# A change to a kernel

A Trainium2 kernel in raw Bass. Each change is traced through the code before it is run; then its result is given, and at the end why.

## The inputs

From the reference program:

~~~python
D_MODEL = 1024
BATCH = 1
SEQ = 1024
DEPTH = 2
GRID_W = 64
CTX_LEN = 256
BRANCH = 256
MIX_WIDTH = 4 * BRANCH
CONV_K = 3
ATT_HEADS = 4
ATT_KV_HEADS = 2
HEAD_DIM = 64
ROPE_THETA = 10000.0
Q_BLOCK = 128
HG_HEADS = 4
HG_DK = BRANCH // HG_HEADS
HG_DV = BRANCH // HG_HEADS
HG_CHUNK = 64
FN_GROUPS = 4
FN_DIM = BRANCH // FN_GROUPS
EPS = 1e-6
IN_SPLITS = (256, 256, 256, 256,
             256, 128, 128, 256,
             256, 256, 256, 256, 256,
             256, 256)
IN_COLS = 3584
DEPTH_2 = 1
N_ATTN_HEADS = 16
QK_NOPE_DIM = 64
QK_ROPE_DIM = 32
V_HEAD_DIM = 64
Q_LORA_RANK = 384
KV_LORA_RANK = 256
ATTN_SCALE = (QK_NOPE_DIM + QK_ROPE_DIM) ** -0.5
N_SSD_HEADS = 16
SSD_HEAD_DIM = 64
SSD_GROUPS = 2
HEADS_PER_GROUP = N_SSD_HEADS // SSD_GROUPS
SSD_STATE = 128
SSD_CONV = 5
SSD_CHUNK = 128
D_INNER = N_SSD_HEADS * SSD_HEAD_DIM
GN = SSD_GROUPS * SSD_STATE
XBC_WIDTH = D_INNER + 2 * GN
ATTN_WIDTH = N_ATTN_HEADS * V_HEAD_DIM
D_FF = 2816
FFN_CONV = 3
def setup_inputs(seed=0):
    out = dict(first_inputs(seed))
    for name, value in second_inputs(seed + 1).items():
        if name != "x":
            out[name + "_2"] = value
    return out
def setup_inputs(seed=0):
    import zlib
    import numpy as np
    out = dict(_drawn_inputs(seed))
    spreads = {}
    factors = {'ctx': 8.0,
     'c_ctx': 6.066,
     'q_norm_g': 8.0,
     'k_norm_g': 8.0,
     'hgrn_lb': 5.538,
     'hgrn_norm_g': 3.657,
     'ctx_2': 3.024,
     'q_norm_2': 8.0,
     'ssd_conv_b_2': 5.704,
     'ssd_d_2': 7.409,
     'ffn_conv_b_2': 8.0}
    for name, (base, spread) in spreads.items():
        noise = np.random.default_rng([zlib.crc32(name.encode()), seed]).standard_normal(out[name].shape)
        drawn = base * np.exp(spread * noise) if base else spread * noise
        out[name] = __import__('jax').numpy.asarray(drawn.astype(out[name].dtype))
    for name, factor in factors.items():
        out[name] = (out[name] * factor).astype(out[name].dtype)
    return out
~~~

## The kernel

This version passes the check below. Parts that the changes do not touch are left out, as marked.

~~~python
import numpy as np
import concourse.bass as bass
import concourse.mybir as mybir
from contextlib import ExitStack
from concourse.alu_op_type import AluOpType as ALU
ACT = mybir.ActivationFunctionType
AX = mybir.AxisListType
F32 = mybir.dt.float32
U32 = mybir.dt.uint32
F32R = mybir.dt.float32r
P = 128
D = 1024
KD = D // P
CTX, LAT = 256, 1024
T = CTX + LAT
NT, CT_, = T // P, CTX // P
BR = 256
EPS = 1e-6
HD = 64
HALF = 512
ALL_BLOCKS = [(0, CTX), (CTX, HALF), (CTX + HALF, HALF)]
# ... lines 22 to 24 left out
QL, KVL, RD, NOPE = 384, 256, 32, 64
NH2 = 16
# ... lines 27 to 32 left out
A_W = 0
W_SLOTS, W_BYTES = 3, KD * HALF * 4
A_A = A_W + W_SLOTS * W_BYTES
# ... lines 36 to 38 left out
class K:
    def __init__(self, nc, dram, out):
        self.nc, self.d, self.out = nc, dram, out
        self.base = None
        self.n = 0
    def at(self, name, shape, offset, dt=F32):
        self.n += 1
        return self.nc.alloc_sbuf_tensor_at(f"{name}_{self.n}", shape, dt, offset=self.base + offset)
    def sems(self, *names):
        self.n += 1
        return [self.nc.alloc_semaphore(f"{n}_{self.n}") for n in names]
    def done(self, sems):
        self.nc.clear_and_free_semaphores(list(sems))
        self.nc.all_engine_barrier(sem_only=True)
class Layout:
    def __init__(self, k, offset, end):
        self.k, self.o, self.end = k, offset, end
# ... lines 56 to 63 left out
    def __init__(self, k, chunks, limit):
        self.k, self.chunks, self.limit = k, chunks, limit
        self.ring = [k.at(f"w{i}", [P, KD, HALF], A_W + i * W_BYTES) for i in range(W_SLOTS)]
        self.landed = [k.nc.alloc_semaphore(f"weights_landed{i}") for i in range(W_SLOTS)]
        self.products = k.nc.alloc_semaphore("products")
        self.count = 0
        self.end = {}
        self.loaded = 0
        self.taken = 0
# ... lines 73 to 78 left out
        _, kt, cols = self.chunks[c]
# ... lines 80 to 94 left out
    def cols(w, a, b, step=HALF):
# ... lines 96 to 134 left out
    nc, ws, ps = k.nc, k.ws, k.ps
# ... lines 136 to 138 left out
    load = {"act": 0, "dve": 0}
# ... lines 140 to 168 left out
        def _(sp):
            ws.load_until(sp, ws.taken)
# ... lines 171 to 190 left out
        def _(act):
            for g in groups:
                if g["by"] == "act":
                    dst = g["job"]["dst"](g["sub"], g["n"])
                    act.wait_ge(ws.products, g["ready"])
                    func = ACT.Silu if g["do"] == "silu" else ACT.Copy
                    act.activation(dst, g["out"], func).then_inc(evac_act, 1)
        @block.vector
        def _(dve):
            for g in groups:
                if g["by"] == "dve":
                    dst = g["job"]["dst"](g["sub"], g["n"])
                    dve.wait_ge(ws.products, g["ready"])
                    if g["do"] == "mul":
                        dve.tensor_tensor(dst, g["out"], dst, ALU.mult).then_inc(evac_dve, 1)
                    else:
                        dve.tensor_copy(dst, g["out"]).then_inc(evac_dve, 1)
    k.done(sems)
def modulation(k):
    nc, ws, ps, d = k.nc, k.ws, k.ps, k.d
    lay = Layout(k, A_A, A_R)
# ... lines 212 to 219 left out
        ws.end[c] = base + i + 1
# ... lines 221 to 232 left out
        def _(sp):
            for i, name in enumerate(("c", "c_ctx", "c_2", "c_ctx_2")):
                src = d[name] if len(d[name].shape) == 1 else d[name][0]
                sp.dma_start(cond[:, i, :], src.rearrange("(k p) -> p k", p=P)).then_inc(cond_in, 16)
            ws.load_until(sp, ws.taken)
        @block.gpsimd
        def _(pool):
            for i in range(n):
                if i >= 4:
                    pool.wait_ge(summed, i - 3)
                pool.dma_start(bias[i % 4][:, :], bias_of(i)).then_inc(bias_in[i % 4], 16)
        @block.scalar
        def _(act):
            act.wait_ge(cond_in, 64)
            act.activation(act_c[:, :, :], cond[:, :, :], ACT.Silu).then_inc(silu_done, 1)
            for i in range(n):
                act.wait_ge(summed, i + 1)
                act.dma_start(d["mod"][:, i * HALF:(i + 1) * HALF], res[i % 4][:, :]).then_inc(stored[i % 4], 16)
            for i in range(4):
                act.wait_ge(stored[i], 16 * ((n - i + 3) // 4))
# ... lines 253 to 265 left out
        def _(dve):
            for i in range(n):
                dve.wait_ge(ws.products, base + i + 1)
                dve.wait_ge(bias_in[i % 4], 16 * (i // 4 + 1))
                if i >= 4:
                    dve.wait_ge(stored[i % 4], 16 * (i // 4))
                dve.tensor_tensor(res[i % 4][:, :], ps[0:2, i % 8, :], bias[i % 4][:, :],
                                  ALU.add).then_inc(summed, 1)
    k.done(sems + bias_in + stored)
def normalize(k, tiles, xt, mod_cols, gain, lay, y=None, gates=None, post=None, pre=None,
              stored=None):
    nc, ps, d = k.nc, k.ps, k.d
# ... lines 278 to 288 left out
    cols = lay("mod_cols", [P, 2, 2, KD])
    gcol = lay("gain_col", [P, KD])
    sems = k.sems("rows_in", "cols_in", "squared", "rooted", "dve_chain", "scaled",
                  "transposed", "evac_act", "evac_dve", "gate_ready")
    (rows_in, cols_in, squared, rooted, chain, scaled, transposed, evac_act, evac_dve, gate_ready) = sems
    x_in = k.sems(*[f"x_in{i}" for i in range(NX)])
    sems = sems + x_in
    if stored is None:
        stored = k.sems(*[f"sum_stored{i}" for i in range(NX)])
        sems = sems + stored
# ... lines 299 to 315 left out
        def _(pool):
            if xt is not None:
                for s in streams if mod_cols else ():
                    for j in range(2):
                        o = mod_cols[j]
                        pool.dma_start(cols[:, s, j, :], d["mod"][s, o:o + D].rearrange("(k p) -> p k", p=P)
                                       ).then_inc(cols_in, 16)
                pool.dma_start(gcol[:, :], gain.rearrange("(k p) -> p k", p=P)).then_inc(cols_in, 16)
# ... lines 324 to 480 left out
    lay = Layout(k, A_C - 1024, A_C)
# ... lines 482 to 485 left out
        def _(sp):
            for j in range(3):
                sp.dma_start(taps[:, :, j], d["conv_w"][layer, j].rearrange("(c p) -> p c", p=P)).then_inc(taps_in, 16)
            k.ws.load_until(sp, k.ws.taken)
# ... lines 490 to 510 left out
def heads_prepare(k, layer, qkv, qt, kt, v, lay):
    nc, d, ps = k.nc, k.d, k.ps
    NH, NQ = 6, 4
# ... lines 514 to 522 left out
    with nc.Block() as block:
        @block.sync
        def _(sp):
            for h in range(NH):
                g = d["q_norm_g"] if h < NQ else d["k_norm_g"]
                sp.dma_start(gains[:, h, :], g[layer:layer + 1, :].to_broadcast([P, HD])).then_inc(tables_in, 16)
            sp.dma_start(cos[:, :, :], d["rope1"][0].rearrange("(t p) f -> p t f", p=P)).then_inc(tables_in, 16)
            sp.dma_start(sin[:, :, :], d["rope1"][1].rearrange("(t p) f -> p t f", p=P)).then_inc(tables_in, 16)
            k.ws.load_until(sp, k.ws.taken)
        @block.gpsimd
        def _(pool):
            for g in range(2):
                src = qkv[:, :, NH * HD + g * HD:NH * HD + (g + 1) * HD]
                pool.memset(v[:, :, g, HD:2 * HD], 1.0)
                pool.tensor_copy(v[:, :, g, 0:HD], src)
                pool.tensor_copy(v[:, :, g, 2 * HD:3 * HD], src)
        @block.vector
        def _(dve):
# ... lines 541 to 558 left out
            for t in range(NT):
                x = qkv[:, t, 0:NH * HD].rearrange("p (h e) -> p h e", h=NH)
                link(dve.tensor_tensor(x, x, stat[:, t, :].unsqueeze(2).to_broadcast([P, NH, HD]), ALU.mult))
                last = dve.tensor_tensor(x, x, gains[:, :, :], ALU.mult)
                if t >= CT_:
# ... lines 564 to 573 left out
                    last = dve.tensor_tensor(x2, o2, t2[:, :, :], ALU.add)
# ... lines 575 to 579 left out
        def _(act):
            act.wait_ge(mean_done, 1)
            act.activation(stat[:, :, :], stat[:, :, :], ACT.Sqrt).then_inc(rooted, 1)
            for t in range(NT):
                act.wait_ge(transposed, t + 1)
                act.copy(qt[0:HD, :, t * P:(t + 1) * P],
                         ps[0:HD, t % 2, :].rearrange("p (h c) -> p h c", h=NQ)).then_inc(q_out, 1)
        @block.tensor
        def _(pe):
            for t in range(NT):
                pe.wait_ge(turned, t + 1)
                if t >= 2:
                    pe.wait_ge(q_out, t - 1)
                    pe.wait_ge(k_out, t - 1)
                for h in range(NH):
                    o = ps[0:HD, t % 2, h * P:(h + 1) * P] if h < NQ else ps[0:HD, 4 + t % 2, (h - NQ) * P:(h - NQ + 1) * P]
# ... lines 596 to 602 stand in the diff
    kl = [lay(f"k_low{i}", [P, T], F32R) for i in range(2)]
    qh = [lay(f"q_high{i}", [P, HALF], F32R) for i in range(2)]
    ql = [lay(f"q_low{i}", [P, HALF], F32R) for i in range(2)]
    pt = [lay2(f"pt{i}", [P, HALF]) for i in range(NPT)]
    mx = [lay2(f"mx{i}", [P, 4]) for i in range(2)]
    rec = lay2("rec", [P, HALF])
    (k_high, k_low, q_high, q_low, s_ready, maxed, turned, row_high, row_set, st_ready, exped, pv_done, chain,
     normed) = sems = k.sems("k_high", "k_low", "q_high", "q_low", "row_scores", "row_maxed", "max_turned",
                             "max_row_high", "max_row_set", "scores", "probs", "pv", "dve_chain", "normed")
    U = len(units)
    q0, k0 = [0], [0]
    for u in units:
# ... lines 615 to 623 stand in the diff
            seen = -1
            for u, w in enumerate(units):
                kid = w["kid"]
                if kid != seen:
                    seen = kid
# ... lines 629 to 640 stand in the diff
                pool.wait_ge(q_high, u + 1)
                pool.tensor_tensor(ql[u % 2][a:b, 0:nq], w["q"][a:b, :], qh[u % 2][a:b, 0:nq].bitcast(F32),
                                   ALU.subtract).then_inc(q_low, 1)
        @block.tensor
        def _(pe):
            def row_scores(u, i):
                w = units[u]
                r0, r1 = w["rows"]
                g = q0[u] + i
                if i == 0:
                    pe.wait_ge(k_high, w["kid"] + 1)
# ... lines 652 to 654 left out
                for b in range(0, w["nk"], HALF):
                    n = min(HALF, w["nk"] - b)
                    mm = pe.matmul(ps[:, b // HALF, 0:n], qh[u % 2][r0:r1, i * P:(i + 1) * P],
                                   kh[w["kid"] % 2][r0:r1, b:b + n], start=True, stop=True)
                mm.then_inc(s_ready, 1)
            def turn(u):
                w = units[u]
                r = w["row"]
# ... lines 663 to 668 stand in the diff
                mm.then_inc(turned, 1)
            def scores(u, i):
                w = units[u]
                r0, r1 = w["rows_max"]
                g, nq = k0[u] + i, w["nq"]
                if i == 0:
                    pe.wait_ge(k_low, w["kid"] + 1)
                    pe.wait_ge(q_low, u + 1)
                    pe.wait_ge(row_set, u + 1)
                if g >= 2:
                    pe.wait_ge(exped, g - 1)
                o = ps[:, 4 + g % 2, 0:nq]
                keys = slice(i * P, (i + 1) * P)
                hi, lo = kh[w["kid"] % 2][r0:r1, keys], kl[w["kid"] % 2][r0:r1, keys]
                pe.matmul(o, hi, qh[u % 2][r0:r1, 0:nq], start=True, stop=False)
                pe.matmul(o, hi, ql[u % 2][r0:r1, 0:nq], start=False, stop=False)
                pe.matmul(o, lo, qh[u % 2][r0:r1, 0:nq], start=False, stop=True).then_inc(st_ready, 1)
            def pv(u, i):
                w = units[u]
                g, n = k0[u] + i, w["nk"] // P
# ... lines 689 to 697 stand in the diff
            for u, w in enumerate(units):
                n = w["nk"] // P
                ahead = list(range(units[u + 1]["nq"] // P)) if u + 1 < U else []
                to_turn = u + 1 < U
                for i in range(n):
# ... lines 703 to 705 left out
                    elif u >= 1:
                        pv(u - 1, len_of(u - 1) - 2 + i)
                    if ahead and (i in (2, 4, 6) or i == 7):
                        row_scores(u + 1, ahead.pop(0))
# ... lines 710 to 715 stand in the diff
                    turn(u + 1)
            for i in range(2):
# ... lines 718 to 723 stand in the diff
                    act.wait_ge(st_ready, g + 1)
                    if g >= NPT:
# ... lines 726 to 734 stand in the diff
                dve.wait_ge(chain, n[0])
            def maxima(u, i):
                w = units[u]
# ... lines 738 to 740 left out
                nb = (w["nk"] + HALF - 1) // HALF
                src = ps[:, 0:nb, :].rearrange("p a b -> p (a b)")[:, 0:w["nk"]]
                dve.tensor_reduce(mx[u % 2][:, i:i + 1], src, AX.X, ALU.max).then_inc(maxed, 1)
            def row(u):
                w = units[u]
                r, nq = w["row"], w["nq"]
                dve.wait_ge(turned, u + 1)
                if u >= 2:
                    dve.wait_ge(st_ready, k0[u - 1])
                dve.wait_ge(q_low, u + 1)
# ... lines 751 to 753 left out
                dve.scalar_tensor_tensor(ql[u % 2][r:r + 1, 0:nq], ps[r:r + 1, 3, 0:nq], -1.0,
                                         qh[u % 2][r:r + 1, 0:nq].bitcast(F32), ALU.mult, ALU.subtract
                                         ).then_inc(row_set, 1)
            def normalise(u):
                w = units[u]
                a, b = (64, 0) if w["odd"] else (0, 64)
                nq, bank = w["nq"], 6 + u % 2
                dve.wait_ge(pv_done, k0[u + 1])
# ... lines 762 to 774 left out
    k.done(sems)
LEVELS = [64, 32, 16, 8, 4, 2, 1]
NL = len(LEVELS)
def recurrence_gates(k, layer, direction, fx, key, lay):
# ... lines 779 to 784 left out
    lb_in, chain, done = sems = k.sems("lb_in", "dve_chain", "act_done")
    LB = layer > 0
    ready = {}
    with nc.Block() as block:
        @block.sync
        def _(sp):
            if LB:
                for j in range(2):
                    sp.dma_start(lbp[:, j, :], d["hgrn_lb"][direction, j].rearrange("(c p) -> p c", p=P)
                                 ).then_inc(lb_in, 16)
            k.ws.load_until(sp, k.ws.taken)
# ... lines 796 to 860 left out
def recurrence(k, direction, q, key, a, v, o, outputs, lay):
    nc, ps, d = k.nc, k.ps, k.d
# ... lines 863 to 869 left out
    S = [lay(f"s{i}", [P, 2, HD]) for i in range(2)]
# ... lines 871 to 886 left out
        def _(sp):
            sp.dma_start(masks[:, :, :], d["level_masks"][direction]).then_inc(masks_in, 16)
            k.ws.load_until(sp, k.ws.taken)
# ... lines 890 to 1042 left out
    nc, ps, d = k.nc, k.ps, k.d
# ... lines 1044 to 1052 left out
        def _(sp):
            sp.dma_start(gain[:, :], d["hgrn_norm_g"][layer].rearrange("(c p) -> p c", p=P)).then_inc(gain_in, 16)
            k.ws.load_until(sp, k.ws.taken)
# ... lines 1056 to 1082 left out
        def _(act):
            st = stat[:, t_from:NT, :]
            act.wait_ge(mean_done, 1)
            act.activation(st, st, ACT.Sqrt).then_inc(rooted, 1)
        @block.tensor
        def _(pe):
            pe.wait_ge(chain, k_scaled[0])
            for g, (t0, tn) in enumerate(groups):
                for c in range(2):
                    for i in range(tn):
                        mm = pe.transpose(ps[:, 2 * g + c, i * P:(i + 1) * P], o[:, t0 + i, c * P:(c + 1) * P],
                                          k.ident[:, :])
                    mm.then_inc(transposed, 1)
    k.done(sems)
def fourier_channels(k, fu, z, lay):
    nc, ps, d = k.nc, k.ps, k.d
    tab = lay("channel_dft", [P, 2, P])
    tab_in, ready, out_act, out_dve = sems = k.sems("table_in", "ready", "out_act", "out_dve")
    with nc.Block() as block:
        @block.sync
        def _(sp):
            sp.dma_start(tab[:, :, :], d["dft_channels"]).then_inc(tab_in, 16)
            k.ws.load_until(sp, k.ws.taken)
        @block.tensor
        def _(pe):
            pe.wait_ge(tab_in, 16)
            for t in range(NT):
                if t >= 4:
                    pe.wait_ge(out_act, t - 3)
                    pe.wait_ge(out_dve, t - 3)
                for c in range(2):
                    pe.matmul(ps[:, 2 * (t % 4) + c, 0:2 * P], fu[:, c, t * P:(t + 1) * P], tab[:, :, :],
                              start=True, stop=True).then_inc(ready, 1)
        @block.scalar
        def _(act):
            for t in range(NT):
                act.wait_ge(ready, 2 * t + 1)
                act.copy(z[:, t, :, 0:P], ps[:, 2 * (t % 4), 0:2 * P].rearrange("p (a b) -> p a b", a=2)
                         ).then_inc(out_act, 1)
        @block.vector
        def _(dve):
            for t in range(NT):
                dve.wait_ge(ready, 2 * t + 2)
                dve.tensor_copy(z[:, t, :, P:2 * P], ps[:, 2 * (t % 4) + 1, 0:2 * P].rearrange("p (a b) -> p a b", a=2)
                                ).then_inc(out_dve, 1)
# ... lines 1128 to 1136 left out
    def fm(cols, dst, do, toks, ct0=0):
# ... lines 1138 to 1141 left out
    lay = Layout(k, A_R, A_C - 1024)
# ... lines 1143 to 1148 left out
    lay = Layout(k, A_R, A_C)
# ... lines 1150 to 1154 left out
    project(k, [tm(HALF, lambda s, n: qkv[:, n, :], "copy", all_tiles),
                fm(BR, lambda c: YT[:, 2 + c, :], "silu", ALL_BLOCKS)])
    heads_prepare(k, layer, qkv, qt, kt, v, spare())
    units = []
    for h in range(4):
        g = h // 2
        for t0, tn in blocks:
# ... lines 1162 to 1168 left out
    lay = Layout(k, A_R, A_C)
# ... lines 1170 to 1172 left out
                tm(BR, lambda s, n: v[:, n, :], "copy", all_tiles),
# ... lines 1174 to 1179 left out
    lay = Layout(k, A_R, A_C)
# ... lines 1181 to 1199 left out
def latents_prepare(k, raw, cqT, ckvT, krT, lay, lay2):
    nc, ps, d = k.nc, k.ps, k.d
# ... lines 1202 to 1207 left out
    (in_, squared, mean_done, rooted, chain, scaled, transposed, out_act, out_dve) = sems = k.sems(
        "tables_in", "squared", "mean_done", "rooted", "dve_chain", "scaled", "transposed", "out_act", "out_dve")
    with nc.Block() as block:
        @block.sync
        def _(sp):
            sp.dma_start(cs[:, 0, :, :], d["rope2_tm"][0].rearrange("(t p) f -> p t f", p=P)).then_inc(in_, 16)
            sp.dma_start(cs[:, 1, :, :], d["rope2_tm"][1].rearrange("(t p) f -> p t f", p=P)).then_inc(in_, 16)
            sp.dma_start(gq[:, :], d["q_norm_2"][0].rearrange("(c p) -> p c", p=P)).then_inc(in_, 16)
            sp.dma_start(gkv[:, :], d["kv_norm_2"][0].rearrange("(c p) -> p c", p=P)).then_inc(in_, 16)
            k.ws.load_until(sp, k.ws.taken)
# ... lines 1218 to 1236 left out
        def _(dve):
# ... lines 1238 to 1257 left out
            def out(t):
# ... lines 1259 to 1262 left out
                dve.tensor_copy(krT[0:RD, t * P:(t + 1) * P], ps[0:RD, 2 * (t % 2) + 1, 2 * P:3 * P]).then_inc(out_dve, 1)
# ... lines 1264 to 1271 left out
        def _(pe):
            for t in range(NT):
                pe.wait_ge(scaled, t + 1)
                if t >= 2:
                    pe.wait_ge(out_dve, t - 1)
                if t - 2 >= CT_:
                    pe.wait_ge(out_act, t - 2 - CT_ + 1)
# ... lines 1279 to 1286 left out
    k.done(sems)
def query_rope(k, cqT, qr, lay, lay2):
    nc, ps, d = k.nc, k.ps, k.d
# ... lines 1290 to 1293 left out
    tab_in, w_in0, w_in1, ready, used, done, chain = sems = k.sems(
        "tables_in", "w_plain_in", "w_swapped_in", "ready", "w_used", "turned", "dve_chain")
    with nc.Block() as block:
        @block.sync
        def _(sp):
            for i in range(2):
                sp.dma_start(tab[:, i, :], d["rope2_fm"][i]).then_inc(tab_in, 16)
            for g in range(4):
                for i, s in enumerate((w_in0, w_in1)):
                    if g >= 1:
                        sp.wait_ge(ready, 4 * g)
# ... lines 1305 to 1308 left out
        def _(pe):
            for g in range(4):
                pe.wait_ge(w_in0, 16 * (g + 1))
                pe.wait_ge(w_in1, 16 * (g + 1))
                for b in range(2):
                    j = 2 * g + b
                    if j >= 2:
                        pe.wait_ge(done, j - 1)
                    for i in range(2):
                        for c in range(3):
                            mm = pe.matmul(ps[:, 2 * (j % 2) + i, :], w[i][:, c, :], cqT[:, c, b * HALF:(b + 1) * HALF],
                                           start=(c == 0), stop=(c == 2))
                        mm.then_inc(ready, 1)
        @block.vector
        def _(dve):
            dve.wait_ge(tab_in, 32)
            for g in range(4):
                for b in range(2):
                    j = 2 * g + b
                    cols = slice(b * HALF, (b + 1) * HALF)
                    dve.wait_ge(ready, 2 * j + 2)
                    dve.tensor_tensor(t1[:, :], ps[:, 2 * (j % 2), :], tab[:, 0, cols], ALU.mult).then_inc(chain, 1)
                    dve.tensor_tensor(t2[:, :], ps[:, 2 * (j % 2) + 1, :], tab[:, 1, cols], ALU.mult).then_inc(chain, 1)
                    dve.wait_ge(chain, 2 * j + 2)
# ... lines 1333 to 1404 stand in the diff
        @block.sync
        def _(sp):
            for dst, src in moves:
                sp.dma_start(dst, src).then_inc(moved, 16)
            sp.wait_ge(moved, 16 * len(moves))
            k.ws.load_until(sp, k.ws.taken)
def ssd_conv(k, j0, raw, conv, xs, bt, ct, btm, lay):
    nc, ps, d = k.nc, k.ps, k.d
    taps = lay("taps", [P, 6, 4])
    taps_in, chain, convolved, activated, transposed, out_act, out_dve = sems = k.sems(
        "taps_in", "dve_chain", "convolved", "activated", "transposed", "out_act", "out_dve")
# ... lines 1416 to 1425 left out
    with nc.Block() as block:
        @block.sync
        def _(sp):
            for i in range(5):
                sp.dma_start(taps[:, i, :], d["ssd_conv_w_2"][0, i, j0 * P:(j0 + 4) * P].rearrange("(c p) -> p c", p=P)
                             ).then_inc(taps_in, 16)
            sp.dma_start(taps[:, 5, :], d["ssd_conv_b_2"][0, j0 * P:(j0 + 4) * P].rearrange("(c p) -> p c", p=P)
                         ).then_inc(taps_in, 16)
            k.ws.load_until(sp, k.ws.taken)
        @block.vector
        def _(dve):
# ... lines 1437 to 1454 left out
            for i, j in enumerate(turned):
                for g, (t0, tn) in enumerate(groups):
# ... lines 1457 to 1460 left out
                    dve.tensor_copy(tm_place(j, t0, tn), ps[:, m % 8, 0:tn * P].rearrange("p (t c) -> p t c", c=P)
                                    ).then_inc(out_dve, 1)
# ... lines 1463 to 1476 left out
        def _(pe):
            for i, j in enumerate(turned):
                pe.wait_ge(activated, j + 1)
                for g, (t0, tn) in enumerate(groups):
# ... lines 1481 to 1483 left out
                    for t in range(tn):
                        mm = pe.transpose(ps[:, m % 8, t * P:(t + 1) * P], place(j)[:, (t0 + t) * P:(t0 + t + 1) * P],
# ... lines 1486 to 1488 left out
ND = 32
def ssd_decays(k, dt, w_end, tot, eac, ac, dta, tri, skip, lay):
    nc, ps, d = k.nc, k.ps, k.d
# ... lines 1492 to 1519 left out
            mark["end"] = link(dve.tensor_tensor(t2[:, :, :], ps[:, 1, 0:N].rearrange("p (t c) -> p t c", t=NT),
                                                 ac[:, :, :], ALU.subtract))
# ... lines 1522 to 1524 left out
        def _(sp):
            sp.dma_start(bias[:, :], d["ssd_dt_bias_2"].rearrange("a b c -> a (b c)").to_broadcast([P, ND])).then_inc(in_, 16)
            sp.dma_start(alog[:, :], d["ssd_a_log_2"].rearrange("a b c -> a (b c)").to_broadcast([P, ND])).then_inc(in_, 16)
            sp.dma_start(tri[:, :, :], d["tri"]).then_inc(in_, 16)
            sp.dma_start(skip[:, :], d["ssd_d_2"][0:1, :].to_broadcast([P, NH2])).then_inc(in_, 16)
            k.ws.load_until(sp, k.ws.taken)
# ... lines 1531 to 1543 left out
        def _(pe):
            pe.wait_ge(chain, mark["dta"])
            for t in range(NT):
                for dr in range(2):
                    mm = pe.matmul(ps[:, 0, t * ND + 16 * dr:t * ND + 16 * dr + 16], tri[:, dr, :],
                                   dta[:, t, 16 * dr:16 * dr + 16], start=True, stop=True)
            mm.then_inc(sums, 1)
            pe.matmul(ps[:, 1, 0:N], ones[:, :], dta[:, :, :].rearrange("p t c -> p (t c)"), start=True, stop=True
                      ).then_inc(sums, 1)
    k.done(sems)
def ssd_scan(k, direction, xs, bt, ct, btm, dt, dta, tri, w_end, tot, eac, ac, y, skip, lay):
    nc, ps, d = k.nc, k.ps, k.d
    order = [0, 1] + list(range(CT_, NT)) if direction == 0 else [1, 0] + list(range(NT - 1, CT_ - 1, -1))
    xw = [lay(f"xw{i}", [P, D]) for i in range(2)]
    S = [lay(f"s{i}", [P, D]) for i in range(2)]
    tmp = lay("tmp", [P, HALF])
    if direction == 0:
        xd = [lay(f"xd{i}", [P, D]) for i in range(2)]
        cb = lay("cb", [P, 2, P])
        E = [lay(f"e{i}", [P, 4, P]) for i in range(2)]
# ... lines 1564 to 1578 left out
        def _(sp):
            k.ws.load_until(sp, k.ws.taken)
# ... lines 1581 to 1725 left out
        def _(act):
            if dr == 0:
                for m in range(len(lat_units) * 8):
                    act.wait_ge(capped, m + 1)
                    act.activation(E[m % 2][:, :, :], E[m % 2][:, :, :], ACT.Exp).then_inc(exped, 1)
    k.done(sems)
def ffn_up(k, XT, G, lay):
    nc, ws, ps, d = k.nc, k.ws, k.ps, k.d
# ... lines 1734 to 1744 left out
    (taps_in, padded, gate_out, chain, convolved, activated, done) = sems = k.sems(
        "taps_in", "padded", "gate_out", "dve_chain", "convolved", "activated", "done")
# ... lines 1747 to 1749 left out
    with nc.Block() as block:
        @block.sync
        def _(sp):
            for i in range(3):
                sp.dma_start(taps[:, i, :], d["ffn_conv_w_2"][0, i].rearrange("(c p) -> p c", p=P)).then_inc(taps_in, 16)
            sp.dma_start(taps[:, 3, :], d["ffn_conv_b_2"][0].rearrange("(c p) -> p c", p=P)).then_inc(taps_in, 16)
            ws.load_until(sp, ws.taken)
        @block.tensor
        def _(pe):
            for jj in range(KF // 2):
                for which in range(2):
                    c = chunks[2 * jj + which]
                    ws.wait(pe, c)
                    for i in range(2):
# ... lines 1764 to 1766 left out
                        for b in range(2):
                            for kk in range(KD):
                                mm = pe.matmul(ps[:, 4 * (j % 2) + 2 * which + b, :], ws.tile(c)[:, kk, i * P:(i + 1) * P],
# ... lines 1770 to 1773 left out
        def _(pool):
            for i in range(2):
                pool.memset(g_raw[i][:, 0:1], 0.0)
                pool.memset(g_raw[i][:, LAT + 1:LAT + 2], 0.0).then_inc(padded, 1)
# ... lines 1778 to 1791 left out
        def _(dve):
# ... lines 1793 to 1804 left out
            def times(j):
                dve.wait_ge(activated, j + 1)
                dve.wait_ge(ws.products, value_ready[j])
                dve.tensor_tensor(G(j), wide(j, 1), act_t[j % 2][:, :], ALU.mult).then_inc(done, 1)
                dve.wait_ge(done, j + 1)
# ... lines 1810 to 1816 left out
    k.done(sems)
def first(k):
# ... lines 1819 to 1821 left out
        def _(sp):
            sp.dma_start(k.ident[:, :], k.d["ident"]).then_inc(in_, 16)
            sp.wait_ge(in_, 16)
    k.done(sems)
def checkpoint(k, n):
    pass
def build_program(nc, d, out):
    k = K(nc, d, out)
    k.base = (nc.sbuf_base + 31) // 32 * 32
    with ExitStack() as ctx:
        k.ps = ctx.enter_context(nc.psum_tensor("ps", [P, 8, HALF], F32))
        k.ident = k.at("ident", [P, P], A_C)
        k.ws = WeightStream(k, *weight_plan(d))
# ... lines 1835 to 1840 left out
        def rows(name, t):
            a = d[name]
            a = a[0] if len(a.shape) == 3 else a
            t0 = t if name.startswith("ctx") else t - CT_
            return a[t0 * P:(t0 + 1) * P, :]
        def tile(t, src, res=False, store=None, yt=None):
# ... lines 1847 to 1858 left out
def second_block(k, XA, rows, tile):
# ... lines 1860 to 1864 left out
    lay = Layout(k, A_R, A_C)
    tail = lambda: Layout(k, A_B + 32 * 1024, A_R)
    attnT = k.at("attn_t", [P, KD, LAT], A_B)
    qr = lay("qr", [P, 4, LAT])
    cqT, ckvT, krT = lay("cq_t", [P, 3, LAT]), lay("ckv_t", [P, 2, T]), lay("kr_t", [P, T])
    after = lay.o
    raw = lay("raw", [P, NT, O2_Z])
    project(k, [dict(mode="tm", x=x, kt=KD, cols=n, toks=all_tiles, do="copy",
                     dst=lambda s, t, o=o, n=n: raw[:, t, o:o + n]) for o, n in ((0, HALF), (HALF, O2_Z - HALF))])
    latents_prepare(k, raw, cqT, ckvT, krT, lay, tail())
    query_rope(k, cqT, qr, Layout(k, after, A_C), tail())
# ... lines 1876 to 1897 stand in the diff
                     dst=lambda s, t, b=b: z[:, t, b * HALF:(b + 1) * HALF]) for b in range(2)])
    spill(k, [(d["attn"].rearrange("(c p) t -> p c t", p=P), attnT[:, :, :]),
              (d["z"].rearrange("(t p) n -> p t n", p=P), z[:, :, :])])
    lay = Layout(k, A_R, A_C)
    xs = lay("xs", [P, NT, D])
    bt, ct, btm = lay("bt", [P, 2, T]), lay("ct", [P, 2, T]), lay("btm", [P, NT, 2 * P])
    taps_lay = lay.o
    raw, conv = k.at("xbc_raw", [P, 4, T], A_B), k.at("xbc_conv", [P, 4, T], A_B + 4 * T * 4)
    for j0 in range(0, 12, 4):
        project(k, [dict(mode="fm", x=x, kt=KD, cols=HALF, toks=ALL_BLOCKS, do="copy",
                         dst=lambda s, n: raw[:, s, ALL_BLOCKS[n][0]:ALL_BLOCKS[n][0] + ALL_BLOCKS[n][1]])])
# ... lines 1909 to 1919 left out
    lay = Layout(k, A_R + KD * T * 4, A_C)
# ... lines 1921 to 1924 left out
    project(k, [dict(mode="tm", kt=2 * KD, cols=HALF, toks=[(t * P, P) for t in range(LAT // P)], do="copy",
                     x=lambda kx, t0, tn: (attnT[:, kx, t0:t0 + tn] if kx < KD else
                                           ssdT[:, kx - KD, CTX + t0:CTX + t0 + tn]),
                     dst=lambda s, t, b=b: mix[:, t, b * HALF:(b + 1) * HALF]) for b in range(2)])
# ... lines 1929 to 1934 left out
    lay = Layout(k, A_R, A_C)
# ... lines 1936 to 1939 left out
    project(k, [dict(mode="tm", kt=KF, cols=HALF, toks=[(t * P, P) for t in range(LAT // P)], do="copy",
                     x=lambda kx, t0, tn: G(kx)[:, t0:t0 + tn],
                     dst=lambda s, t, b=b: down[:, t, b * HALF:(b + 1) * HALF]) for b in range(2)])
# ... lines 1943 to 1947 left out
    normalize(k, final, None, None, None, Layout(k, A_R, A_C), y=down, gates=M2 + 5 * D,
              post=d["ffn_post_norm_2"][0], stored=k.out_stored)
# ... lines 1950 to 1955 left out
        same = s // (2 * h) == t // (2 * h)
# ... lines 1957 to 1984 left out
def layouts(inputs):
    wq = np.asarray(inputs["w_q_up_2"])[0].reshape(QL, NH2, NOPE + RD)
# ... lines 1987 to 1990 left out
    return dict(wq_nope=c(wq[:, :, :NOPE]).reshape(QL, -1), wq_rope=c(rope).reshape(QL, -1),
                wq_rope_sw=c(rope[:, :, swap]).reshape(QL, -1), wk_nope=c(wkv[:, :, :NOPE]).reshape(KVL, -1),
                wv=c(wkv[:, :, NOPE:]).reshape(KVL, -1))
# ... lines 1994 to 2009 left out
~~~

## The check

Each version is built for the chip and then run in the instruction-level simulator with its race detector on. The run must end, and the outputs must be finite and agree with the reference within bounds. A version can fail by a data race, a semaphore race, a deadlock, NaN or inf, wrong values, a read of memory that it has not written, or a refusal by the build. The simulator fills memory that was never written with NaN and refuses most reads of bytes that still belong to an earlier tile. The race detector takes semaphore waits and drains, with what follows from them, as order. Queue order serves between TensorE's matmuls and transposes, except in the row-tile case below; on another engine it does not order a compute instruction's write after an earlier compute instruction's read, whatever the distance. It also counts as data races, when nothing orders them, two engines on one PSUM bank and 32-partition quadrant, reads included; two matmuls from different row tiles of one tiling mode into one bank and quadrant; and two Pool instructions in which different Q7 cores both read or both write the same 16 partitions, the cores being counted from each operand's start partition. A wait on an engine's compute instruction covers its earlier compute instructions. Most reads of SBUF or PSUM bytes last written under another tensor's name are refused, padding included.

## Change 1, to the kernel above

~~~diff
--- before.py
+++ after.py
@@ -596,7 +596,7 @@
                     mm = pe.transpose(o, qkv[:, t, h * HD:(h + 1) * HD], k.ident[:, :])
                 mm.then_inc(transposed, 1)
     k.done(sems)
-def attention(k, units, lay, lay2, scale, gated):
+def attention(k, units, lay, lay2, scale, gated, pairs=None):
     nc, ps = k.nc, k.ps
     NPT = 4
     kh = [lay(f"k_high{i}", [P, T], F32R) for i in range(2)]
@@ -615,9 +615,18 @@
         q0.append(q0[-1] + u["nq"] // P)
         k0.append(k0[-1] + u["nk"] // P)
     last_of = {w["kid"]: u for u, w in enumerate(units)}
+    if pairs:
+        pairs.uses(pv_done, q_low, k_low, lambda p: k0[4 * p])
+        sems = sems + pairs.sems
+    def groups_at(u, i):
+        if pairs and u % 4 >= 2 and u // 4 + 1 < pairs.n and i in (0, 1, 3, 5):
+            return [(u // 4 + 1, 4 * (u % 4 - 2) + (0, 1, 3, 5).index(i))]
+        return []
     with nc.Block() as block:
         @block.sync
         def _(sp):
+            if pairs:
+                pairs.load(sp)
             k.ws.load_until(sp, k.ws.taken)
         @block.gpsimd
         def _(pool):
@@ -629,12 +638,16 @@
                     a, b = w["rows_max"]
                     if kid >= 2:
                         pool.wait_ge(st_ready, k0[last_of[kid - 2] + 1])
+                    if pairs:
+                        pairs.wait_keys(pool, u // 4)
                     pool.tensor_copy(kh[kid % 2][a:b, :], w["k"][a:b, :]).then_inc(k_high, 1)
                     pool.wait_ge(k_high, kid + 1)
                     pool.tensor_tensor(kl[kid % 2][a:b, :], w["k"][a:b, :], kh[kid % 2][a:b, :].bitcast(F32),
                                        ALU.subtract).then_inc(k_low, 1)
                 a, b = w["rows"]
                 nq = w["nq"]
+                if pairs and u % 4 == 0:
+                    pairs.place_rope(pool, u // 4)
                 if u >= 2:
                     pool.wait_ge(st_ready, k0[u - 1])
                 pool.tensor_copy(qh[u % 2][a:b, 0:nq], w["q"][a:b, :]).then_inc(q_high, 1)
@@ -663,6 +676,8 @@
                 pe.wait_ge(maxed, q0[u + 1])
                 if u >= 1:
                     pe.wait_ge(row_set, u)
+                if pairs:
+                    pairs.wait_bank(pe, u)
                 for i in range(w["nq"] // P):
                     mm = pe.matmul(ps[r:r + 1, 3, i * P:(i + 1) * P], mx[u % 2][:, i:i + 1], k.ident[:, :],
                                    start=True, stop=True)
@@ -689,9 +704,14 @@
                 if i == 0 and u >= 2:
                     pe.wait_ge(normed, u - 1)
                 pe.wait_ge(exped, g + 1)
+                if pairs and i == 0:
+                    pairs.wait_values(pe, u // 4)
                 pe.matmul(ps[:, 6 + u % 2, 0:w["nq"]], w["v"](i), pt[g % NPT][:, 0:w["nq"]],
                           start=(i == 0), stop=(i == n - 1)).then_inc(pv_done, 1)
             len_of = lambda u: units[u]["nk"] // P
+            if pairs:
+                for g in range(8):
+                    pairs.products(pe, 0, g)
             for i in range(units[0]["nq"] // P):
                 row_scores(0, i)
             turn(0)
@@ -710,6 +730,10 @@
                     elif not ahead and to_turn:
                         turn(u + 1)
                         to_turn = False
+                    for p, g in groups_at(u, i):
+                        if g % 4 == 0:
+                            pe.wait_ge(row_set, u + 1)
+                        pairs.products(pe, p, g)
                 for i in ahead:
                     row_scores(u + 1, i)
                 if to_turn:
@@ -718,6 +742,9 @@
                 pv(U - 1, len_of(U - 1) - 2 + i)
         @block.scalar
         def _(act):
+            if pairs:
+                for g in range(8):
+                    pairs.evacuate(act, 0, g)
             for u, w in enumerate(units):
                 for i in range(w["nk"] // P):
                     g = k0[u] + i
@@ -726,9 +753,13 @@
                         act.wait_ge(pv_done, g - NPT + 1)
                     act.activation(pt[g % NPT][:, 0:w["nq"]], ps[:, 4 + g % 2, 0:w["nq"]], ACT.Exp,
                                    scale=scale).then_inc(exped, 1)
+                    for p, g in groups_at(u, i):
+                        pairs.evacuate(act, p, g)
         @block.vector
         def _(dve):
             n = [0]
+            if pairs:
+                pairs.constant_rows(dve)
             def link(ins):
                 ins.then_inc(chain, 1)
                 n[0] += 1
@@ -1333,72 +1364,100 @@
                     dve.tensor_tensor(qr[:, g, cols], t1[:, :], t2[:, :], ALU.add).then_inc(done, 1)
                     dve.wait_ge(done, j + 1)
     k.done(sems)
-def pair_projections(k, p, cqT, ckvT, krT, qr, Q, Kt, V, wts):
-    nc, ps, d = k.nc, k.ps, k.d
-    wq, wk, wv = wts
-    (w_in, q_ready, k_ready, v_ready, out_act, out_dve) = sems = k.sems(
-        "weights_in", "q_ready", "k_ready", "v_ready", "out_act", "out_dve")
-    with nc.Block() as block:
-        @block.sync
-        def _(sp):
-            for dst, src in ((wq, "wq_nope"), (wk, "wk_nope"), (wv, "wv")):
-                sp.dma_start(dst[:, :, :], d[src][:, p * P:(p + 1) * P].rearrange("(c p) n -> p c n", p=P)
-                             ).then_inc(w_in, 16)
-            k.ws.load_until(sp, k.ws.taken)
-        @block.tensor
-        def _(pe):
-            pe.wait_ge(w_in, 48)
-            for b in range(2):
-                for c in range(3):
-                    mm = pe.matmul(ps[:, b, :], wq[:, c, :], cqT[:, c, b * HALF:(b + 1) * HALF],
-                                   start=(c == 0), stop=(c == 2))
-                mm.then_inc(q_ready, 1)
-            for b, (t0, tn) in enumerate(ALL_BLOCKS):
+class PairProjections:
+    def __init__(self, k, n, cqT, ckvT, krT, qr, Q, Kt, V, wts):
+        self.k, self.n = k, n
+        self.cqT, self.ckvT, self.krT, self.qr, self.Q, self.Kt, self.V, self.wts = cqT, ckvT, krT, qr, Q, Kt, V, wts
+        self.sems = k.sems("pair_weights_in0", "pair_weights_in1", "pair_products", "pair_out", "rope_placed",
+                           "rows_zeroed", "rows_set")
+        self.w_in = self.sems[0:2]
+        self.ready, self.out, self.placed, self.zeroed, self.rows_set = self.sems[2:]
+    def uses(self, pv_done, q_low, k_low, pv_before):
+        self.pv_done, self.q_low, self.k_low, self.pv_before = pv_done, q_low, k_low, pv_before
+    def load(self, sp):
+        for p in range(self.n):
+            if p >= 2:
+                sp.wait_ge(self.ready, 8 * (p - 1))
+            for dst, src in zip(self.wts[p % 2], ("wq_nope", "wk_nope", "wv")):
+                sp.dma_start(dst[:, :, :], self.k.d[src][:, p * P:(p + 1) * P].rearrange("(c p) n -> p c n", p=P)
+                             ).then_inc(self.w_in[p % 2], 16)
+    def products(self, pe, p, g):
+        ps, ckvT, cqT = self.k.ps, self.ckvT, self.cqT
+        wq, wk, wv = self.wts[p % 2]
+        if g == 0:
+            pe.wait_ge(self.w_in[p % 2], 48 * (p // 2 + 1))
+        if p or g:
+            pe.wait_ge(self.out, 8 * p + g)
+        if g < 3:
+            t0, tn = ALL_BLOCKS[g]
+            for c in range(2):
+                mm = pe.matmul(ps[:, 3, 0:tn], wk[:, c, :], ckvT[:, c, t0:t0 + tn], start=(c == 0), stop=(c == 1))
+        elif g < 5:
+            b = g - 3
+            for c in range(3):
+                mm = pe.matmul(ps[:, 3, :], wq[:, c, :], cqT[:, c, b * HALF:(b + 1) * HALF],
+                               start=(c == 0), stop=(c == 2))
+        else:
+            for t in range(4 * (g - 5), min(4 * (g - 4), NT)):
                 for c in range(2):
-                    mm = pe.matmul(ps[:, 2 + b, 0:tn], wk[:, c, :], ckvT[:, c, t0:t0 + tn],
-                                   start=(c == 0), stop=(c == 1))
-                mm.then_inc(k_ready, 1)
-            for t in range(NT):
-                for c in range(2):
-                    mm = pe.matmul(ps[:, 5 + t // 4, (t % 4) * P:(t % 4 + 1) * P], ckvT[:, c, t * P:(t + 1) * P],
+                    mm = pe.matmul(ps[:, 3, (t % 4) * P:(t % 4 + 1) * P], ckvT[:, c, t * P:(t + 1) * P],
                                    wv[:, c, :], start=(c == 0), stop=(c == 1))
-                if t % 4 == 3 or t == NT - 1:
-                    mm.then_inc(v_ready, 1)
-        @block.scalar
-        def _(act):
-            for b in range(2):
-                act.wait_ge(q_ready, b + 1)
-                act.copy(Q[0][0:64, b * HALF:(b + 1) * HALF], ps[0:64, b, :])
-                act.copy(Q[1][64:128, b * HALF:(b + 1) * HALF], ps[64:128, b, :])
-            for b, (t0, tn) in enumerate(ALL_BLOCKS[:2]):
-                act.wait_ge(k_ready, b + 1)
-                act.copy(Kt[0][0:64, t0:t0 + tn], ps[0:64, 2 + b, 0:tn])
-                act.copy(Kt[1][64:128, t0:t0 + tn], ps[64:128, 2 + b, 0:tn])
-        @block.vector
-        def _(dve):
-            h = 2 * p
-            dve.memset(Q[1][32:64, :], 0.0)
-            dve.tensor_copy(Q[0][64:96, :], qr[32 * (h % 4):32 * (h % 4) + 32, h // 4, :])
-            dve.tensor_copy(Q[1][0:32, :], qr[32 * (h % 4) + 32:32 * (h % 4) + 64, h // 4, :])
-            if p == 0:
-                dve.tensor_copy(Kt[0][64:96, :], krT[0:RD, :])
-                dve.tensor_copy(Kt[1][0:32, :], krT[0:RD, :])
-                dve.memset(Kt[0][96:97, :], 1.0)
-                dve.memset(V[:, :, 64:128], 1.0)
-                dve.memset(Kt[1][32:64, :], 0.0).then_inc(out_dve, 1)
-                dve.wait_ge(out_dve, 1)
-                dve.memset(Kt[1][32:33, :], 1.0)
-            t0, tn = ALL_BLOCKS[2]
-            dve.wait_ge(k_ready, 3)
-            dve.tensor_copy(Kt[0][0:64, t0:t0 + tn], ps[0:64, 4, 0:tn])
-            dve.tensor_copy(Kt[1][64:128, t0:t0 + tn], ps[64:128, 4, 0:tn])
-            for g in range(3):
-                n = min(4, NT - 4 * g)
-                dve.wait_ge(v_ready, g + 1)
-                src = ps[:, 5 + g, 0:n * P].rearrange("p (t c) -> p t c", c=P)
-                dve.tensor_copy(V[:, 4 * g:4 * g + n, 0:64], src[:, :, 0:64])
-                dve.tensor_copy(V[:, 4 * g:4 * g + n, 128:192], src[:, :, 64:128])
-    k.done(sems)
+        mm.then_inc(self.ready, 1)
+    def evacuate(self, act, p, g):
+        ps, Q, Kt, V = self.k.ps, self.Q, self.Kt, self.V[p % 2]
+        act.wait_ge(self.ready, 8 * p + g + 1)
+        if g < 3:
+            t0, tn = ALL_BLOCKS[g]
+            if g == 0 and p:
+                act.wait_ge(self.k_low, 2 * p)
+            act.copy(Kt[0][0:64, t0:t0 + tn], ps[0:64, 3, 0:tn])
+            act.copy(Kt[1][64:128, t0:t0 + tn], ps[64:128, 3, 0:tn]).then_inc(self.out, 1)
+        elif g < 5:
+            cols = slice((g - 3) * HALF, (g - 2) * HALF)
+            if g == 3 and p:
+                act.wait_ge(self.q_low, 4 * p)
+            act.copy(Q[0][0:64, cols], ps[0:64, 3, :])
+            act.copy(Q[1][64:128, cols], ps[64:128, 3, :]).then_inc(self.out, 1)
+        else:
+            t0 = 4 * (g - 5)
+            n = min(4, NT - t0)
+            if g == 5 and p >= 2:
+                act.wait_ge(self.pv_done, self.pv_before(p - 1))
+            src = ps[:, 3, 0:n * P].rearrange("p (t e) -> p t e", t=n)
+            act.copy(V[:, t0:t0 + n, 0:HD], src[:, :, 0:HD])
+            act.copy(V[:, t0:t0 + n, 2 * HD:3 * HD], src[:, :, HD:2 * HD]).then_inc(self.out, 1)
+    def wait_bank(self, pe, u):
+        p = u // 4
+        issued = 8 * (p + 1) + (4 if u % 4 == 3 and p + 1 < self.n else 0)
+        pe.wait_ge(self.out, issued)
+    def wait_values(self, pe, p):
+        if p == 0:
+            pe.wait_ge(self.rows_set, 1)
+        pe.wait_ge(self.out, 8 * (p + 1))
+    def wait_keys(self, pool, p):
+        if p == 0:
+            pool.wait_ge(self.rows_set, 1)
+        pool.wait_ge(self.out, 8 * p + 3)
+    def place_rope(self, pool, p):
+        h, Q, qr = 2 * p, self.Q, self.qr
+        if p:
+            pool.wait_ge(self.q_low, 4 * p)
+        pool.wait_ge(self.k_low, 2 * p + 1)
+        pool.tensor_copy(Q[0][64:96, :], qr[32 * (h % 4):32 * (h % 4) + 32, h // 4, :])
+        pool.tensor_copy(Q[1][0:32, :], qr[32 * (h % 4) + 32:32 * (h % 4) + 64, h // 4, :]).then_inc(self.placed, 1)
+        pool.wait_ge(self.placed, p + 1)
+        pool.wait_ge(self.out, 8 * p + 5)
+    def constant_rows(self, dve):
+        Q, Kt, V, krT = self.Q, self.Kt, self.V, self.krT
+        dve.memset(Q[1][32:64, :], 0.0)
+        dve.tensor_copy(Kt[0][64:96, :], krT[0:RD, :])
+        dve.tensor_copy(Kt[1][0:32, :], krT[0:RD, :])
+        dve.memset(Kt[0][96:97, :], 1.0)
+        for v in V:
+            dve.memset(v[:, :, HD:2 * HD], 1.0)
+        dve.memset(Kt[1][32:64, :], 0.0).then_inc(self.zeroed, 1)
+        dve.wait_ge(self.zeroed, 1)
+        dve.memset(Kt[1][32:33, :], 1.0).then_inc(self.rows_set, 1)
 def spill(k, moves):
     (moved,) = sems = k.sems("moved")
     with k.nc.Block() as block:
@@ -1876,22 +1935,21 @@
     lay = Layout(k, after, A_C)
     Kt = [lay(f"kt{i}", [P, T]) for i in range(2)]
     Q = [lay(f"q{i}", [P, LAT]) for i in range(2)]
-    V = lay("v", [P, NT, 3 * HD])
-    end = lay.o
+    room = Layout(k, A_W, A_A)
+    V = [lay("v0", [P, NT, 3 * HD]), room("v1", [P, NT, 3 * HD])]
     lw = tail()
-    wts = [lw("wq", [P, 3, P]), lw("wk", [P, 2, P]), lw("wv", [P, 2, P])]
+    wts = [[lw(f"wq{i}", [P, 3, P]), lw(f"wk{i}", [P, 2, P]), lw(f"wv{i}", [P, 2, P])] for i in range(2)]
+    pairs = PairProjections(k, NH2 // 2, cqT, ckvT, krT, qr, Q, Kt, V, wts)
+    units = []
     for p in range(NH2 // 2):
-        pair_projections(k, p, cqT, ckvT, krT, qr, Q, Kt, V, wts)
-        units = []
-        ring_room = Layout(k, A_W, A_A)
         for odd in range(2):
             for b in range(2):
                 units.append(dict(
                     rows=(0, P) if odd else (0, 96), rows_max=(0, P) if odd else (0, 97), row=32 if odd else 96,
-                    odd=odd, nq=HALF, nk=T, q=Q[odd][:, b * HALF:(b + 1) * HALF], k=Kt[odd][:, :], kid=odd,
-                    v=(lambda i, odd=odd: V[:, i, odd * HD:odd * HD + P]),
+                    odd=odd, nq=HALF, nk=T, q=Q[odd][:, b * HALF:(b + 1) * HALF], k=Kt[odd][:, :], kid=2 * p + odd,
+                    v=(lambda i, p=p, odd=odd: V[p % 2][:, i, odd * HD:odd * HD + P]),
                     out=attnT[odd * HD:(odd + 1) * HD, p, b * HALF:(b + 1) * HALF]))
-        attention(k, units, ring_room, ring_room, 96 ** -0.5, False)
+    attention(k, units, room, room, 96 ** -0.5, False, pairs)
     k.ws.limit = len(k.ws.chunks)
     z = k.at("z", [P, LAT // P, D], A_R)
     project(k, [dict(mode="tm", x=x, kt=KD, cols=HALF, toks=lat_tiles, do="silu",
~~~

### Trace

1. The diff, hunk by hunk.
 - `attention` gains `pairs=None`.
 - `pairs.uses(...)`, `sems + pairs.sems` and `groups_at(u, i)` are added. SP runs `pairs.load`, which fills two weight slots under `w_in[0..1]`.
 - Pool gains `wait_keys` before the Kt copy, and at `u % 4 == 0` `place_rope`, which writes Q[0][64:96] and Q[1][0:32].
 - `turn` gains `wait_bank` (PSUM bank 3). `pv` gains `wait_values`. PE gets a prologue of eight product groups, and later groups inside the unit loop.
 - ACT gets matching `evacuate` calls. DVE gets `constant_rows`.
 - `pair_projections`, a block per pair with its own barrier, becomes class `PairProjections`, whose products all go to bank 3.
 - `second_block` makes one attention call over 32 units, with kid 0 to 15. V[1] lies in `room` (the weight ring), the weights are doubled in the tail, and `end` is dropped.

2. Constants. U = 32, nk/P = 10 and nq/P = 4, so k0[u] = 10u and q0[u] = 4u. Pair p has units 4p to 4p+3. `groups_at` at u%4 = 2 yields g 0,1,2,3 of the next pair at i = 0,1,3,5, and at u%4 = 3 it yields g 4..7. Units 30 and 31 yield none, since 7 + 1 < 8 is false. Total `out` and `ready` are both 64.

3. Space. Is `room` big enough? The ring is 3 × 16384 = 49152 bytes. V[1] takes 10·192·4 = 7680. kh and kl take 2·5120 each, 20480 together. qh and ql take 2·2048 each, 8192 together. pt takes 8192, mx 2·16 (64 if padded to 32 each), rec 2048. The sum is 46656, which leaves 2496.
 The tail holds 2 × (1536 + 1024 + 1024) = 7168. `xbc_raw` and `xbc_conv` fill 40960 bytes from A_B, while the tail starts 32768 above A_B. That suggests at least 8192 if A_R follows them; the line setting A_R is left out.

4. Could weights stream into V[1] meanwhile? `k.ws.limit = len(k.ws.chunks)` is still set only after attention. The replaced code put attention buffers in this same ring while calling `load_until(sp, ws.taken)`. The body of `load_until` is left out; no printed line adds a load.

5. Bank 3: does it have two owners at once? Row scores use banks 0 to 2 (1280 columns), scores 4 and 5, pv 6 and 7, and `maxima` reads `0:nb` with nb = 3. Bank 3 is shared by `turn` (PE write, DVE read) and the products (PE write, ACT read).
 - turn(0) waits out >= 8, after the prologue.
 - Unit 2, i = 0: products(1,0) follow `pe.wait_ge(row_set, 3)`, so row(2) has read turn(2), and `out >= 8`.
 - g = 1..3 wait out 9, 10, 11. turn(3) comes at i = 8, since `ahead` empties at i = 7. It waits 8·1 + 4 = 12, so the four evacuations are over.
 - Unit 3, i = 0: row_set >= 4, then g = 4..7. turn(4) waits 8·2 = 16. turn(5) and turn(6) also wait 16, and no products come between.
 - turn(31): 64, the last value.
 PE, ACT and DVE are ordered on the bank throughout. Product matmuls and `turn` all use K = 128 from partition 0, so row tiles do not differ. Every group closes before the next opens in bank 3, so a bit clear there harms no open sum: the pv groups sit in banks 6 and 7, and the Trainium skill's PSUM page confines the clear to the output's own bank.

6. Kt overwritten while Pool still reads the old pair? For p = 1, ACT at unit 2, i = 0 waits `k_low >= 2`, meaning the subtracts of kids 0 and 1 are done; Pool alone reads Kt. DVE's constant rows lie on other partitions than ACT's [0:64] of Kt[0] and [64:128] of Kt[1]. Pool's next read, kid 2, waits out >= 11, which is g 0..2. Closed.

7. Q the same way. ACT g = 3 for pair 1 (unit 2, i = 5) waits `q_low >= 4`, through unit 3. Pool's unit 3 needs st_ready >= k0[2] = 20, scores of units 0 and 1, which precede unit 2, so there is no cycle. `place_rope(1)` waits q_low 4 and then writes partitions ACT does not write. Then out >= 13 covers g = 4, produced in unit 3 at i = 0, before row_scores(4,0) at i = 2 needs `q_high`. Q[1][32:64] is ordered by `rows_set` in `wait_keys`. For p = 0 the same calls wait only on the prologue.

8. Pool cores: `place_rope` shifts partitions, so does another Q7 core meet the same 16 partitions? In the first copy cores 0 and 1 write 64-95 and read 0-31 or 64-95; in the second they write 0-31 and read 32-63 or 96-127. Neither writes nor reads overlap between the two. Earlier Pool work ends with the subtract carrying `k_low`, waited as `2 * p + 1`. Later work follows `pool.wait_ge(self.placed, p + 1)`. This matters because, in the Trainium skill's GPSIMD reference, consecutive Pool instructions are no barrier between cores. All operands are SBUF, as Pool requires. Closed.

9. kh/kl reuse: kid 2 at unit 4 waits st_ready >= k0[last_of[0]+1] = 20, all scores of units 0 and 1; kid 3 waits 40. Even kids always take slot 0, with 97 rows written and read. When slot 0 of qh goes from odd unit 2 to even unit 4, row(4) rewrites row 96 after `q_low >= 5` and st_ready >= 30. Both the Pool write and the PE reads are ordered.

10. V: pair 1 fills V[1], unused before, with columns 64:128 set in `constant_rows`. Pair 2's g = 5 reaches V[0] at unit 7, i = 1, behind `pv_done >= k0[4] = 40`, all pv of pair 0. Those ended in unit 4's first trips. Reads: pv(4,0) waits out >= 16, pv(0,0) also `rows_set`. Group g = 7 has tiles 8 and 9 only, n = 2 on both sides. Every byte read is written under the same tensor name.

11. Weights: pair 2's DMA waits ready >= 8, the end of pair 0's products. PE waits `48 * (p // 2 + 1)`, so 48, 48, 96, 96 and so on. Pair p+2 is issued only after PE passed pair p's wait, so two pairs never share a semaphore in flight. That meets the Trainium skill's DMA warning about shared completion counts. The three DMAs of one pair are awaited in full.

12. Deadlock: at (u, i) ACT runs exp and then evacuate. PE runs scores, pv of i−2 and row scores before the product. Those pv need only earlier exps, and scores need exped g−1, so PE reaches the product while ACT waits on it. The evacuation's other waits are on Pool progress tied to earlier units (steps 6 and 7) or pv counts 40 and up, long past. The product's row_set wait repeats one that scores(u,0) already makes. SP's weight waits trail by a pair. No cycle appears.

13. Semaphore ends: each new semaphore is raised by one engine, or by DMAs on one queue. All are appended to `sems` and cleared in `k.done` after the block. First-block calls pass no `pairs`, so every new branch is skipped.

14. Weighing: no fault was found. The riskiest new accesses are the bank 3 products between two `turn` calls, closed by `row_set` u+1 and `wait_bank`, and the shifted Pool copies, closed by `k_low` and `placed`. What remains is the tail's size, whose line is left out. The forecast is a pass.

Verdict before the run: it passes the check (chance of passing: 87 in 100).

### Result

The version passed the check.

## Why change 1 passed

A near version failed with a data race:

~~~text
RaceCondition: Serialization hazard (Pool instruction with Q7 core 4 writing SBUF partitions 64-79 then Pool instruction with Q7 core 0 writing SBUF partitions 64-79): the earlier instruction is Pool instruction #610 and engine Pool is only synchronized with Pool instructions through #609 when the current instruction issues; two Q7 cores both reading, or both writing, the same 16 SBUF partitions at the same time can corrupt data and hang the Pool engine (seen on trn2 hardware). Make the Pool engine wait for the earlier instruction's completion before it issues the current one.
Earlier instruction:
[cut]
~~~

From that version to this one:

~~~diff
--- before.py
+++ after.py
@@ -1443,4 +1443,5 @@
         if p:
             pool.wait_ge(self.q_low, 4 * p)
+        pool.wait_ge(self.k_low, 2 * p + 1)
         pool.tensor_copy(Q[0][64:96, :], qr[32 * (h % 4):32 * (h % 4) + 32, h // 4, :])
         pool.tensor_copy(Q[1][0:32, :], qr[32 * (h % 4) + 32:32 * (h % 4) + 64, h // 4, :]).then_inc(self.placed, 1)
~~~

The tightest place is `place_rope` on Pool. At the first unit of each pair, Pool copies `kh`, waits `k_high`, subtracts into `kl`, then places the rope rows. The subtract starts at partition 0 and covers 97 rows, so its core 4 writes partitions 64-79. `pool.tensor_copy(Q[0][64:96, :], ...)` starts at 64, so its core 0 writes the same partitions, in another tensor.

The rule, from the check and the message: different Q7 cores both writing, or both reading, the same 16 partitions need between the instructions a wait or an explicit drain that covers the earlier one, cores counted from each operand's start. Queue order does not serve.

The near version lacks only `pool.wait_ge(self.k_low, 2 * p + 1)`. Its message shows core 4, then core 0, on 64-79, with #610 unwaited and Pool synchronized through #609. Likely #609 is the `kh` copy, covered by the `k_high` wait, and #610 the subtract. `q_low` at `4 * p` cannot serve: it is skipped for pair 0 and otherwise covers only work before the new subtract.

The added wait needs the subtract of kid 2p, the (2p+1)-th `k_low` increment. `placed` then separates both copies from the following `qh` copy.

On a chip. No chip run of this version is shown, and a pass in the simulator leaves that open.

The trace in hindsight. Step 8 decided it: it counted cores from the start partitions and closed the pair with `k_low`, as the near run confirms. Two side claims are false. Step 7: "For p = 0 the same calls wait only on the prologue"; `place_rope` for pair 0 also waits `k_low` at 1, for Pool's own subtract in unit 0, and `placed` at 1. Step 12: "Those pv need only earlier exps"; `pv` at i = 0 also waits `normed` (u - 1, from unit 2 on) and, through `wait_values`, `out` at 8 * (p + 1), plus `rows_set` for pair 0. No cycle follows, as the pass shows. Step 3's tail bound and step 4's loader rested on left-out lines; the pass settles both for the simulator.

To carry over. When Pool copies to a shifted start partition are added beside Pool work starting at 0, count cores from each operand's start and, where different cores both write or both read the same 16 partitions, require a wait or an explicit drain that covers the earlier Pool instruction, even for different tensors.
